# A change to a kernel

A Trainium2 kernel in raw Bass. Each change is traced through the code before it is run; then its result is given, and at the end why.

## The inputs

From the reference program:

~~~python
D_MODEL = 1024
BATCH = 1
SEQ = 512
DEPTH = 1
POOL_WINDOWS = (2, 4, 8, 16)
POOL_GROUPS = len(POOL_WINDOWS)
POOL_GROUP_W = 128
POOL_W = POOL_GROUPS * POOL_GROUP_W
N_HEADS = 8
HEAD_DIM = 64
N_KV_GROUPS = 2
HEADS_PER_GROUP = N_HEADS // N_KV_GROUPS
ATTN_W = N_HEADS * HEAD_DIM
KV_W = N_KV_GROUPS * HEAD_DIM
N_KV_SLOTS = 6
N_NSA_BRANCHES = 3
CMP_BLOCK = 32
CMP_STRIDE = 16
CMP_HIDDEN = 128
SEL_BLOCK = 64
N_SELECT = 16
WINDOW = 512
QUERY_CHUNK = 16
ROPE_THETA = 500000.0
ROT_DIM = HEAD_DIM // 4
N_MERGE = 2
D_FF = 2816
CONV_WIDTH = 3
IN_W = POOL_W + ATTN_W + N_KV_SLOTS * KV_W + N_HEADS * N_NSA_BRANCHES + N_MERGE * D_MODEL
RMS_EPS = 1e-6
NEG_INF = -1e30
SEL_FORCE = 1e9
DEPTH_2 = 2
CHUNK = 64
Q_BLOCK = 128
EPS = 1e-6
GLA_HEADS = 4
GLA_DK = 64
GLA_DV = 128
GLA_RANK = 16
GLA_TAU = 16.0
DSA_HEADS = 4
DSA_HD = 128
IDX_HEADS = 8
IDX_HD = 64
TOPK_MAX = 256
DIFF_HEADS = 4
DIFF_HD = 64
BR_W = 512
N_BRANCH = 3
N_IN = int(sum(SIZES))
F32 = jnp.float32
def setup_inputs(seed=0):
    out = dict(first_inputs(seed))
    for name, value in second_inputs(seed + 1).items():
        if name != "x":
            out[name + "_2"] = value
    return out
def setup_inputs(seed=0):
    import zlib
    import numpy as np
    out = dict(_drawn_inputs(seed))
    spreads = {}
    factors = {'q_norm_g': 8.0,
     'k_norm_g': 8.0,
     'conv_b': 8.0,
     'norm_g_2': 2.858,
     'gla_ba_2': 2.958,
     'gla_norm_g_2': 7.579,
     'dsa_qn_g_2': 8.0,
     'dsa_kn_g_2': 8.0,
     'diff_qn_g_2': 8.0,
     'diff_kn_g_2': 8.0,
     'diff_lq1_2': 3.294,
     'diff_lk1_2': 8.0,
     'diff_lk2_2': 8.0}
    for name, (base, spread) in spreads.items():
        noise = np.random.default_rng([zlib.crc32(name.encode()), seed]).standard_normal(out[name].shape)
        drawn = base * np.exp(spread * noise) if base else spread * noise
        out[name] = jnp.asarray(drawn.astype(out[name].dtype))
    for name, factor in factors.items():
        out[name] = (out[name] * factor).astype(out[name].dtype)
    return out
~~~

## The kernel

This version passes the check below. Parts that the changes do not touch are left out, as marked.

~~~python
from contextlib import ExitStack
import numpy as np
import concourse.bass as bass
from concourse import mybir
F32 = mybir.dt.float32
F32R = mybir.dt.float32r
BF16 = mybir.dt.bfloat16
I32 = mybir.dt.int32
ALU = mybir.AluOpType
ACT = mybir.ActivationFunctionType
AX = mybir.AxisListType
P = 128
S = 512
D = 1024
KT = D // P
QT = S // P
# ... lines 17 to 31 left out
STEP = 384
EVEN = 13 * P
TRI = 1280
KOFF = (0, 512, 896, 1152)
# ... lines 36 to 62 left out
BLOCK2 = [("gki", 2, 2), ("iq", 2, 2), ("bq", 2, 2), ("bk", 2, 2), ("bv", 2, 2), ("bgate", 4, 2), ("bz", 2, 2),
          ("cq", 2, 2), ("ck", 2, 2), ("cv", 2, 2), ("bbr", 2, 4), ("cz", 2, 2), ("cgate", 4, 2),
# ... lines 65 to 73 left out
WIDE = ("gki", "bq", "bk", "bv", "cq", "ck", "cv", "cz", "gv", "gz")
# ... lines 75 to 83 left out
def section(name, l=None):
    if l is None:
        return POS1[name]
    c, n, t, per = POS2[name]
    return CHUNKS1 + CHUNKS2 * l + c, n, TILES1 + TILES2 * l + t, per
def two_block_kernel(nc, x_in, pos_in, w_in, vec_in, cst_in, msk_in, cmpw_in, small_in, out):
    with ExitStack() as ctx:
        def sb(name, shape, dt):
            return ctx.enter_context(nc.sbuf_tensor(name, shape, dt))
        def sem(name):
            return ctx.enter_context(nc.semaphore(name))
# ... lines 95 to 103 left out
        work = sb("work", [P, 15360], F32)
# ... lines 105 to 107 left out
        work_r = nc.alloc_sbuf_tensor_at("work_r", [P, 15360], F32R, offset=work_at)
# ... lines 109 to 117 left out
        po = [ctx.enter_context(nc.psum_tensor(f"po{i}", [P, S], F32)) for i in range(2)]
# ... lines 119 to 126 left out
        def rv(at, *dims):
            n = int(np.prod(dims))
            v = split[:, at:at + n]
            if len(dims) == 2:
                v = v.rearrange("p (a b) -> p a b", a=dims[0])
            elif len(dims) == 3:
                v = v.rearrange("p (a b c) -> p a b c", a=dims[0], b=dims[1])
            return v
# ... lines 135 to 142 left out
        mm_done, a_free = sem("mm_done"), sem("a_free")
        evac = sem("evac")
# ... lines 145 to 150 left out
        gain_in, zeros_in, w_zero = sem("gain_in"), sem("zeros_in"), sem("w_zero")
        vec_rest = sem("vec_rest")
        w_first, w_half, sq_two, msk_done = sem("w_first"), sem("w_half"), sem("sq_two"), sem("msk_done")
        xg_hi, xg_lo = sem("xg_hi"), sem("xg_lo")
        sq_ready, sq_acc, ss_done, root_ready = sem("sq_ready"), sem("sq_acc"), sem("ss_done"), sem("root_ready")
        inv_ready, inv_spread, t_ready = sem("inv_ready"), sem("inv_spread"), sem("t_ready")
        h_free, nrm_hi, nrm_lo = sem("h_free"), sem("nrm_hi"), sem("nrm_lo")
        ik_scaled, vn_in = sem("ik_scaled"), sem("vn_in")
        post = sem("post")
        rope_red, rope_sin = sem("rope_red"), sem("rope_sin")
        cmp_in, blk_ready, hid_done, hid_out = sem("cmp_in"), sem("blk_ready"), sem("hid_done"), sem("hid_out")
        kvc_done = sem("kvc_done")
        hid_silu, hid_turned = sem("hid_silu"), sem("hid_turned")
# ... lines 164 to 169 stand in the diff
        pool_in, pool_mm, poolw_in = sem("pool_in"), sem("pool_mm"), sem("poolw_in")
        part_hi = sem("part_hi")
        ff_conv, ff_silu, ff_prod, ff_hi = sem("ff_conv"), sem("ff_silu"), sem("ff_prod"), sem("ff_hi")
        ff_lo = sem("ff_lo")
        sum_made, sum_high, sum_low, a_split = sem("sum_made"), sem("sum_high"), sem("sum_low"), sem("a_split")
        seven_done, seven_kept, seven_read = sem("seven_done"), sem("seven_kept"), sem("seven_read")
        ik_turned, ik_out = sem("ik_turned"), sem("ik_out")
        ix_parts, ix_done, ix_relu = sem("ix_parts"), sem("ix_done"), sem("ix_relu")
        x_ready = sem("x_ready")
        y_ready, y_lo, m_lo = sem("y_ready"), sem("y_lo"), sem("m_lo")
        lam_in, lam_sum, lam_exp = sem("lam_in"), sem("lam_sum"), sem("lam_exp")
        o_done, pool_out = sem("o_done"), sem("pool_out")
        wa2_hi, wa2_lo, alr_split = sem("wa2_hi"), sem("wa2_lo"), sem("alr_split")
# ... lines 183 to 221 left out
        def three(out_ap, a, b, start, stop):
            (ah, al), (bh, bl) = a, b
            nc.tensor.matmul(out_ap, ah, bh, start=start, stop=False)
            nc.tensor.matmul(out_ap, ah, bl, start=False, stop=False)
            return nc.tensor.matmul(out_ap, al, bh, start=False, stop=stop)
# ... lines 227 to 239 left out
        def pe_tile(pe, t, par, product):
            if not (isinstance(t, int) and t < 2):
                pe.wait_ge(evac, t - 1)
            product(pp[par]).then_inc(mm_done, 1)
        def pe_fm(pe, name, l, h, kt, cols, ready=None, late=None, only=None, first=0, chunks=2):
            c0, n, t0, per = section(name, l)
            par0, slot0 = par_of(name, l)
            def body(j):
                for k in range(min(chunks, n)):
# ... lines 249 to 252 left out
                    if late is not None and isinstance(j, int) and 2 * j + k == 0:
                        t = t0
                        for part in late:
                            for m in range(per):
# ... lines 257 to 265 left out
                                for x in part:
# ... lines 267 to 269 left out
                                    last = three(pp[(par0 + k * per + m) % 2][:, :], (wh[:, x, cc], wl[:, x, cc]),
                                                 (h[0][:, x, :], h[1][:, x, :]), x == late[0][0], x == late[1][-1])
                                if part is late[1]:
                                    last.then_inc(mm_done, 1)
                        continue
                    for m in range(per):
                        t = t0 + (2 * j + k) * per + m
                        def product(bank):
# ... lines 278 to 282 left out
                            for x in range(kt):
                                cc = slice(m * P, m * P + P)
                                last = three(bank[:, :], (wh[:, x, cc], wl[:, x, cc]),
# ... lines 286 to 292 left out
        def pe_tm(pe, name, l, cols):
            c0, n, t0, per = section(name, l)
            par0, slot0 = par_of(name, l)
            for k in range(n):
# ... lines 297 to 299 left out
                for i in range(QT):
                    def product(bank):
                        for x in range(KT):
                            tt = slice(i * P, i * P + P)
                            last = three(bank[:, 0:cols], (hhi[:, x, tt], hlo[:, x, tt]),
# ... lines 305 to 307 left out
        def pe_tile_part(pe, name, l, n, part, parts):
# ... lines 309 to 320 left out
            if part == parts - 1:
                last.then_inc(mm_done, 1)
# ... lines 323 to 325 left out
        def act_tiles(act, name, l, evacuate, only=None):
            c0, n, t0, per = section(name, l)
            par0, slot0 = par_of(name, l)
            def body(j):
                for k in range(min(2, n)):
                    for m in range(per):
                        t = t0 + (2 * j + k) * per + m
                        act.wait_ge(mm_done, t + 1)
# ... lines 334 to 344 left out
        def dve_next(dve, name, l, after=None):
# ... lines 346 to 382 left out
        def dve_last(dve, n, t, bank):
            dve.wait_ge(mm_done, t + 1)
# ... lines 385 to 415 left out
        def pe_raw(pe, n, name, l, j, step, width=P):
# ... lines 417 to 425 left out
            if m == 0 and step == 0:
# ... lines 427 to 431 left out
                last = three(bank, (wh[:, KT - 1, cc], wl[:, KT - 1, cc]), (hhi[:, KT - 1, :], hlo[:, KT - 1, :]), False, True)
# ... lines 433 to 436 left out
            for x in range(KT if m > 0 else 0):
                last = three(pp[(par0 + j) % 2][0:width, :], (wh[:, x, cc], wl[:, x, cc]), (hhi[:, x, :], hlo[:, x, :]),
# ... lines 439 to 441 left out
            last.then_inc(mm_done, 1)
# ... lines 443 to 456 left out
        def act_swap(act, n, k):
            if k < KT - 1:
                act.wait_ge(h_free, 7 * n + k + 1)
            else:
                act.wait_ge(mm_done, swap_tile(n) + 1)
# ... lines 462 to 538 left out
        t_at = [(split_f, split, 8192 + 1024 * i) for i in range(3)] + [(work, work_r, 14336)]
        t_f, t_lo_r = [four(f, at, 256) for f, _, at in t_at], [four(r, at, 256) for _, r, at in t_at]
        t_hi_r = [four(work_r, 8192 + 1024 * i, 256) for i in range(4)]
        raw_q, hi_q, lo_q, low_f = [[[w[:, 1, :].rearrange("p (k n) -> p k n", k=KT)[:, 4 * x:4 * x + 4, P * m:P * m + P]
                                      for x in range(2)] for m in range(2)] for w in (wraw, whi, wlo, wlo_f)]
        s_f = [low_f[1][0]] + [four(work, 4096 + 512 * (2 * i + 1), P) for i in range(1, 4)]
        s_lo_r = [lo_q[1][0]] + [four(work_r, 4096 + 512 * (2 * i + 1), P) for i in range(1, 4)]
        s_hi_r = [hi_q[1][0]] + [four(work_r, 4096 + 512 * 2 * i, P) for i in range(1, 4)]
        S_ORDER = (1, 0, 3, 2)
        bank_1, bank_2, bank_3, bank_4, bank_5, bank_6 = (b[:, 0:256] for b in (pt[0], pt[1], ps[0], ps[1], po[1], po[0]))
        bank_7 = bank_1
        def seven_no(r, k):
            return (0, 0, ROUNDS[1] // 2)[r] + k // 2
        pt_r = [[rv(2560 * b + TRI * y, TRI) for y in range(2)] for b in range(2)]
# ... lines 553 to 558 stand in the diff
        mw = [rv(1024, 2 * KT * S).rearrange("p (x y s) -> p y x s", y=2, s=S)[:, y, :, :] for y in range(2)]
        yn = [rv(1024, 4, S), rv(3072, 4, S)]
        MW_X = (4, 5, 6, 7, 0, 1, 2, 3)
        merged = wv(0, KT, S)
        q_tm_l, k_tm_l, c_f = wv(4096, 4, S), wv(6144, 4, S), wv(8192, 4, S)
        relu_f = [wv(10240 + 512 * b, S) for b in range(4)]
        sc_f = [None, wv(12800, 256), wv(13056, 384), wv(13440, S)]
        selm = wv(13952, 640).bitcast(BF16)
        iw_f, ik_f = wv(14592, 4, 8), wv(14624, S)
        inv8 = stat[:, 56:60]
        iqr = [rv(2048 * y, 4, S) for y in range(2)]
        ikr = [rv(4096 + 512 * y, 512) for y in range(2)]
        z_b, cq_tm, ck_tm, z_c = xT[:, 0:4, :], xT[:, 4:8, :], wv(4096, 4, S), wv(6144, 4, S)
        o_tm, osq_f = xT[:, 4:8, :], wv(14848, S)
# ... lines 573 to 576 left out
        ya = [rv(7168 + 2048 * y, 4, S) for y in range(2)]
        gq_f, kd_f, za_f, la_f = wv(6144, 2, S), wv(7168, 4, 256), wv(8192, 4, 256), wv(9216, 4, 256)
        gv_f, gk_f = wv(10240, 4, S), gki[:, :, 0:256]
        alr_s, wa2_s = rv(9216, S), rv(9728, 256)
        st_f = [wv(12288 + 256 * b, 2, P) for b in range(4)]
        la_r, sufr = [rv(4096 + 1024 * y, 1024) for y in range(2)], rv(6144, P)
        dec_f = wv(14848, 2, 8)
        ln_ss, ln_root, ln_inv = nst[:, 0:64], nst[:, 104:168], nst[:, 168:232]
        r1 = [nst[:, 232 + 4 * b:236 + 4 * b] for b in range(2)]
        def sq_c(x):
            return wv(10240 + 512 * x, S) if x < 4 else wv(13312 + 512 * (x - 4), S)
        nmx = [stat[:, 4 * b:4 * b + 4] for b in range(2)]
        rsum = [stat[:, 8 + 4 * b:12 + 4 * b] for b in range(2)]
        rcp = [stat[:, 16 + 4 * b:20 + 4 * b] for b in range(2)]
        lam, nlam = stat[:, 24:32], stat[:, 32:34]
        def p_of(base, b):
# ... lines 593 to 604 stand in the diff
            return slice(64 * kv, 64 * kv + 2 * N_CMP)
        def pe_scores(pe, u, i, q, k, rows):
            w = P * (i + 1)
            if 4 * u + i >= 2:
                pe.wait_ge(ex_done, 4 * u + i - 1)
            bank = ps[i % 2]
            three(bank[:, 0:w], [x[rows, i * P:i * P + P] for x in q], [x[rows, 0:w] for x in k], True,
                  True).then_inc(sc_ready, 1)
        def mask_chunk(block):
            nc.vector.memset(block[0:CH, CH:P], NEG)
        def mask_causal(block):
            nc.vector.tensor_tensor(block, block, msk[:, M_TRI:M_TRI + P], ALU.add)
        def dve_max(dve, u, i):
            dve.wait_ge(sc_ready, 4 * u + i + 1)
# ... lines 619 to 634 left out
        def p_buf(s, g):
            return wv(P1 + TRI * (2 * (s % 2) + g), TRI)
# ... lines 637 to 646 left out
        def diff_turns(s, u):
            return (u,) if s == 4 else ((), (0,), (1,), (2, 3))[u]
# ... lines 649 to 655 left out
        def pe_score_pair(pe, s, i):
# ... lines 657 to 659 left out
            elif s >= 2 and i == 2:
                pe.wait_ge(pt_hi, 8 * (s - 1))
                pe.wait_ge(pt_lo, 8 * (s - 1))
# ... lines 663 to 724 left out
        def turned(s, g, kb, i):
            return p_buf(s, g)[:, OFF[i] + kb * P:OFF[i] + kb * P + P]
        def pe_turn_pair(pe, s, kbs):
            if kbs[0] == 0:
# ... lines 729 to 731 left out
            n = 8 * s + 2 * kbs[0]
            for g in range(2):
                if n >= 2:
                    pe.wait_ge((pt_hi, pt_lo)[g], n)
                for kb in kbs:
                    for i in range(kb, QT):
                        at = (i - kb) * P + (turn_at(kb) if len(kbs) > 1 else 0)
                        last = nc.tensor.transpose(pt[g][:, at:at + P],
                                                   p_buf(s, g)[:, OFF[i] + kb * P:OFF[i] + kb * P + P], ident)
                last.then_inc(tr_done, len(kbs))
        def act_pt_pair(act, s, kbs):
            act.wait_ge(tr_done, 8 * s + 2 * kbs[0] + len(kbs))
            for kb in kbs:
                for i in range(kb, QT):
                    at = (i - kb) * P + (turn_at(kb) if len(kbs) > 1 else 0)
                    last = nc.scalar.activation(turned(s, 0, kb, i), pt[0][:, at:at + P], ACT.Copy)
            last.then_inc(pt_hi, 2 * len(kbs))
        def dve_pt_pair(dve, s, kbs):
            dve.wait_ge(tr_done, 8 * s + 2 * kbs[0] + 2 * len(kbs))
            for kb in kbs:
                for i in range(kb, QT):
                    at = (i - kb) * P + (turn_at(kb) if len(kbs) > 1 else 0)
                    last = nc.vector.tensor_copy(turned(s, 1, kb, i), pt[1][:, at:at + P])
            last.then_inc(pt_lo, 2 * len(kbs))
        def pe_pv_pair(pe, s, kb):
# ... lines 757 to 763 left out
            pe.wait_ge(pt_hi, 8 * s + 2 * kb + 2)
            pe.wait_ge(pt_lo, 8 * s + 2 * kb + 2)
            for i in range(kb, QT):
                for g in range(2):
                    at = P * b + 64 * g
                    last = nc.tensor.matmul(po[g][y_rows(g), i * P:i * P + P], v32[:, kb, at:at + 64], turned(s, g, kb, i),
                                            start=(b + kb + i == 0), stop=False)
                    if kb == QT - 1:
                        last.then_inc(pv_done, 1)
            if kb == QT - 1 and b == 1:
# ... lines 774 to 776 left out
                for g in range(2):
                    nc.tensor.matmul(po[g][y_rows(g), :], vc_z(t)[:, 64 * g:64 * g + 64], ct_f[g], start=False,
                                     stop=True).then_inc(o_done, 1)
        def act_pt(act, v, kb):
            w = S - P * kb
            act.wait_ge(tr_done, 4 * v + kb + 1)
            nc.scalar.activation(pt_r[v % 2][0][:, KOFF[kb]:KOFF[kb] + w], pt[kb % 2][:, 0:w],
                                 ACT.Copy).then_inc(pt_hi, 1)
        def dve_pt(dve, v, kb):
            w = S - P * kb
            dve.wait_ge(pt_hi, 4 * v + kb + 1)
            nc.vector.tensor_tensor(pt_r[v % 2][1][:, KOFF[kb]:KOFF[kb] + w], pt[kb % 2][:, 0:w],
                                    pt_r[v % 2][0][:, KOFF[kb]:KOFF[kb] + w].bitcast(F32),
                                    ALU.subtract).then_inc(pt_lo, 1)
        def pe_pv(pe, v, kb, vals, bank, start, stop):
            pe.wait_ge(pt_lo, low_no(v) + kb + 1)
            w = S - P * kb
            last = three(bank[:, kb * P:S], [x[:, kb, :] for x in vals],
                         [x[:, KOFF[kb]:KOFF[kb] + w] for x in pt_r[v % 2]], start, stop)
            if kb == QT - 1:
                last.then_inc(pv_done, 1)
        def split_pool(pool, parts, src):
            nc.gpsimd.tensor_copy(parts[0], src)
            pool.drain()
            return nc.gpsimd.tensor_tensor(parts[1], src, parts[0].bitcast(F32), ALU.subtract)
# ... lines 802 to 813 left out
        def act_branch(act, name, l, post0, branch, also=None):
            c0, n, t0, per = section(name, l)
            par0, slot0 = par_of(name, l)
            for k in range(n):
                for m in range(4):
                    tt = 4 * k + m
                    act.wait_ge(mm_done, t0 + tt + 1)
# ... lines 821 to 826 left out
        def pe_branch(pe, name, l, operand, ready, chunks=None, tiles=range(4)):
            c0, n, t0, per = section(name, l)
            par0, slot0 = par_of(name, l)
            for k in chunks or range(n):
# ... lines 831 to 833 left out
                for m in tiles:
                    def product(bank):
# ... lines 836 to 839 left out
                        for x in range(4):
                            cc = slice(m * P, m * P + P)
                            last = three(bank[:, :], (wh[:, x, cc], wl[:, x, cc]), (y[0][:, x, :], y[1][:, x, :]),
# ... lines 843 to 845 left out
        def act_out(act, name, l, dst, norm):
            c0, _, t0, _ = section(name, l)
            par0, slot0 = par_of(name, l)
            for n in range(KT):
                if n < 7:
                    act.wait_ge(mm_done, t0 + n + 1)
# ... lines 852 to 881 left out
        U1 = 16
# ... lines 883 to 885 left out
        def pe_tm_tile(pe, name, l, n, first=0, end=KT, ready=None):
# ... lines 887 to 894 left out
            for x in range(first, end):
                if ready is not None:
                    ready(x)
                last = three(pp[(par0 + n) % 2][:, 0:256], (hhi[:, x, tt], hlo[:, x, tt]), (wh[:, x, :], wl[:, x, :]),
                             x == 0, x == KT - 1)
            if end == KT:
                last.then_inc(mm_done, 1)
        def act_tm_tile(act, name, l, n, dst, func=ACT.Copy, convert=True):
            c0, _, t0, _ = section(name, l)
            par0, slot0 = par_of(name, l)
            act.wait_ge(mm_done, t0 + n + 1)
# ... lines 906 to 913 left out
        def wide_bank(name, l, i):
            par0, _ = par_of(name, l)
            return po[i] if name in FOUR_BANKS and i < 2 else pp[(par0 + i) % 2]
        def pe_wide(pe, name, l, p, first=0, end=4, ready=None):
# ... lines 918 to 933 left out
            if end == 4 and half == 1:
                last.then_inc(mm_done, 1)
            if end == 4 and half == 0 and i == QT - 1:
                last.then_inc(a_free, 1)
        def act_wide(act, name, l, i, dst, func=ACT.Copy):
            act.wait_ge(mm_done, section(name, l)[2] + i + 1)
# ... lines 940 to 968 left out
        def pe_turn(pe, v, kb, src):
            if kb == 0:
                pe.wait_ge(p_ready, v - U1 + PAIRS + 1)
            pe.wait_ge(pt_lo, low_no(v) + kb - 1)
            for i in range(kb, QT):
                last = nc.tensor.transpose(pt[kb % 2][:, (i - kb) * P:(i - kb + 1) * P],
                                           src[:, OFF[i] + kb * P:OFF[i] + kb * P + P], ident)
            last.then_inc(tr_done, 1)
        def turn_bank(kbs, kb):
            if len(kbs) > 1:
                return pt[0][:, turn_at(kb):turn_at(kb) + P * (QT - kb)]
            return pt[kb % 2][:, 0:P * (QT - kb)]
        def pe_turn_attn(pe, l, v, s, kbs):
            if kbs[0] == 0:
# ... lines 983 to 991 stand in the diff
                                               attn(s)[:, STEP * i + kb * P:STEP * i + kb * P + P], ident)
            last.then_inc(tr_done, len(kbs))
# ... lines 994 to 1006 stand in the diff
            w = P * (2 + p // 4)
            at = 2 * P * (p // 2) if p < 4 else 0
            return (ps, pt)[p % 2][g][:, at:at + w]
        def dots_done(l, p, g):
            return 24 * l + (4 * (p % 2) + 4 if p < 4 else 2 * p + g + 1)
        def pe_dots(pe, l, p):
            i, hp, e = 1 + p // 4, p % 4, 24 * l + 2 * p
            w = P * (i + 1)
            if p == 0:
                pe.wait_ge(ix_parts, l + 1)
            if e >= 4 and p not in (2, 3):
                pe.wait_ge(ix_relu, e - 2)
            for x, y in ((0, 0), (0, 1), (1, 0)):
# ... lines 1020 to 1045 left out
                                                   op0=ALU.mult, op1=ALU.add).then_inc(ix_acc, 1)
        def dve_topk(dve, i):
            m8 = stat[:, 48:56]
            w, sc = P * (i + 1), sc_f[i]
            dve.drain()
            nc.vector.memset(sc[0:64, w - CH:w], NEG)
            for _ in range(TOPK // 8):
                dve.drain()
                nc.vector.max(m8, sc)
                dve.drain()
                nc.vector.match_replace(sc, m8, sc, TAKEN)
            dve.drain()
            nc.vector.tensor_scalar(selm[:, OFF[i]:OFF[i] + w], sc, TAKEN, NEG, ALU.is_gt,
                                    ALU.mult)
# ... lines 1060 to 1066 stand in the diff
                for g in range(2):
                    rows = y_rows(g)
                    last = nc.tensor.matmul(diff_bank(s, i, g)[:, at:at + w], qr[s % 2][x][rows, i * P:i * P + P],
                                            kr[s % 2][y][rows, 0:w], start=(x + y == 0 and i != 1),
                                            stop=(x == 1 and i != 0))
                    if x == 1 and i != 0:
                        last.then_inc(sc_ready, 2 if i == 1 else 1)
        def act_exp_diff(act, l, s, rows):
            n = 4 * (U1 + 12 * l + 4) + 8 * s
            for g in range(2):
                act.wait_ge(mx_ready, n + bank_no(rows[0], g))
                for i in rows:
                    w, c = P * (i + 1), 2 * i + g
                    dst = p2_f[i] if g else attn(s)[:, STEP * i:STEP * i + w]
                    nc.scalar.activation(dst, diff_bank(s, i, g)[:, SC_AT[i]:SC_AT[i] + w], ACT.Exp, bias=pnmx[s % 2][:, c:c + 1],
                                         accum_out=psum_[s % 2][:, c:c + 1]).then_inc(ex_done, 1)
        def dve_combine(dve, l, s, i):
            w = P * (i + 1)
            dve.wait_ge(ex_done, 4 * (U1 + 12 * l + 4) + 8 * s + ex_no(i, 1))
# ... lines 1086 to 1091 left out
            p1 = attn(s)[:, STEP * i:STEP * i + w]
# ... lines 1093 to 1121 left out
        def key_bank(s):
            return po[1] if s < 2 else po[0]
        T_LAYER = 24
        D_BANKS = (po[0], po[1], ps[0], ps[1])
        GLA_OUT = {4: (0, 1, 2, 3), 8: (4, 5, 6, 7)}
        def pe_layer(pe, l):
# ... lines 1128 to 1153 left out
            tb, v0, u0 = T_LAYER * l, U1 + 8 * l, U1 + 12 * l
            pe.wait_ge(ln_fin, 2 * l + 1)
            pe_t(pe, po[0], q_tm_l[:, 0, :])
            pe_t(pe, po[1], k_tm_l[:, 0, :])
            pe_tile_part(pe, "bz", l, 3, 0, 1)
            pe.wait_ge(ix_relu, 24 * l + 24)
            for s in range(4 + 1):
                if s < 4:
                    pe.wait_ge(t_lo, tb + 2 * s + 2)
                for i in range(QT):
                    if s < 4:
                        pe_scores(pe, u0 + s, i, qr[s % 2], kr[s % 2], slice(0, P))
                    pe_wide(pe, ("cq", "ck", "cv")[s // 2], l, 4 * (s % 2) + i, 0, 2)
                    if s >= 2 and i == 0:
                        pe_pv(pe, v0 + s - 2, 3, vr[s % 2], po[s % 2], False, True)
                    if s >= 1 and i >= 1:
# ... lines 1170 to 1173 left out
                        pe_pv(pe, v0 + s - 1, i - 1, vr[(s - 1) % 2], po[(s - 1) % 2], i == 1, False)
                    if s >= 1:
                        pe_turn(pe, v0 + s - 1, i, p_of(P_DSA, (s - 1) % 2))
                    if s < 3 and i == 1:
                        if s == 2:
                            pe.wait_ge(y_ready, 4 * l + 1)
                        pe_t(pe, po[s % 2], q_tm_l[:, s + 1, :])
# ... lines 1181 to 1184 left out
                    pe_wide(pe, ("cq", "ck", "cv")[s // 2], l, 4 * (s % 2) + i, 2, 4)
            pe_pv(pe, v0 + 3, 3, vr[1], po[1], False, True)
            for p in range(4, 8):
                pe_wide(pe, "cv", l, p)
            pe_branch(pe, "bbr", l, lambda k: yr, y_parts(pe, l))
            pe.wait_ge(y_ready, 4 * l + 4)
            for p in range(6):
                pe_wide(pe, "cz", l, p)
            tb, v0 = tb + 8, v0 + 4
            pe.wait_ge(ln_fin, 2 * l + 2)
            pe_t(pe, ps[0], cq_tm[:, 0, :])
            pe_t(pe, ps[1], ck_tm[:, 0, :])
            for p in range(6, 8):
                pe_wide(pe, "cz", l, p)
            for s in range(4 + 1):
                if s < 4:
# ... lines 1201 to 1207 stand in the diff
                        pe_tile_part(pe, "cgate", l, 2 * s + i // 2, 2 * (i % 2), 4)
# ... lines 1209 to 1219 stand in the diff
                        if s == 2:
                            pe.wait_ge(o_turned, 4 * l + 1)
                        pe_t(pe, po[s % 2], cq_tm[:, s + 1, :])
                    if s < 3 and i == 2:
                        if s > 0:
                            pe.wait_ge(t_lo, tb + 2 * s + 3)
                        pe_t(pe, key_bank(s), ck_tm[:, s + 1, :])
                    if s < 4:
# ... lines 1228 to 1237 stand in the diff
            last.then_inc(z_done, 1)
            for p in range(4, 8):
                pe_wide(pe, "gv", l, p)
            pe_tile_part(pe, "gq", l, 0, 0, 1)
            for x in range(4):
                pe.wait_ge(y_scaled, 8 * l + x + 1)
                pe_t(pe, D_BANKS[x], o_tm[:, x, :])
            pe_tile_part(pe, "gq", l, 1, 0, 1)
            pe.wait_ge(g_la, l + 1)
            pe.wait_ge(t_lo, tb + 12)
            for hp in range(2):
                for i in range(QT):
                    nc.tensor.matmul(po[0][:, 8 * hp + 2 * i:8 * hp + 2 * i + 2], la_f[:, i, hp * P:hp * P + P],
# ... lines 1251 to 1293 left out
        def act_layer(act, l):
            n0 = 2 + l
            act_after_first(act, "gki", l)
            for i in range(QT):
                act.wait_ge(mm_done, section("gki", l)[2] + i + 1)
# ... lines 1299 to 1304 left out
            def query_high(n):
                act.wait_ge(mm_done, t0 + n + 1)
# ... lines 1307 to 1340 left out
            for i in range(QT):
                act_wide(act, "bv", l, i, c_f[:, i, :])
# ... lines 1343 to 1347 left out
            tb, v0, u0 = T_LAYER * l, U1 + 8 * l, U1 + 12 * l
            c0, _, t0, _ = section("bz", l)
            par0, slot0 = par_of("bz", l)
            for n in range(4):
                if n == 3:
                    act_t(act, tb, qr[0][0], po[0], col(V_DQ + l))
                    act_t(act, tb + 1, kr[0][0], po[1], col(V_DK + l))
                act.wait_ge(mm_done, t0 + n + 1)
# ... lines 1356 to 1358 left out
            for s in range(4 + 1):
                for i in range(QT):
                    if s < 4:
                        if i == 0 and s >= 2:
                            act.wait_ge(tr_done, 4 * (v0 + s - 2) + 4)
                        act_exp(act, u0 + s, i, p_of(P_DSA, s % 2))
                    if s >= 1:
                        if i == 0:
                            act.wait_ge(pv_done, v0 + s - 2)
                        act_pt(act, v0 + s - 1, i)
                    if s < 3 and i == 1:
                        act_t(act, tb + 2 * s + 2, qr[(s + 1) % 2][0], po[s % 2], col(V_DQ + l))
                    if s < 3 and i == 2:
                        act_t(act, tb + 2 * s + 3, kr[(s + 1) % 2][0], key_bank(s), col(V_DK + l))
                    name, p = ("cq", "ck", "cv")[s // 2], 4 * (s % 2) + i
# ... lines 1374 to 1376 left out
                    if half == 1 and s == 4:
                        act.wait_ge(v_in, 4 * l + 4)
                        act_wide(act, name, l, t, c_f[:, t, :])
# ... lines 1380 to 1383 left out
            act.wait_ge(pv_done, v0 + 3)
# ... lines 1385 to 1387 left out
            act_after_first(act, "cv", l)
            for x in range(2, 4):
                nc.scalar.activation(sq_c(x), cq_tm[:, x, :], ACT.Square).then_inc(ln_sq, 1)
                act_wide(act, "cv", l, x, c_f[:, x, :])
            act_after_second(act, "cv", l)
            act_branch(act, "bbr", l, POST_BR(l, 0), br2_f, lambda tt: tt < 4 and nc.scalar.activation(
# ... lines 1394 to 1399 left out
            tb, v0 = tb + 8, v0 + 4
# ... lines 1401 to 1407 left out
            for s in range(4 + 1):
                for i in range(QT):
                    if s < 4:
                        if i == 0 and s >= 2:
                            act.wait_ge(tr_done, 4 * (v0 + s - 2) + 4)
# ... lines 1413 to 1416 left out
                    if s >= 1 and diff_turns(s, i):
                        act_turned_attn(act, v0 + s - 1, s - 1, diff_turns(s, i))
                    if s < 3 and i == 1:
                        act_t(act, tb + 2 * s + 2, qr[(s + 1) % 2][0], po[s % 2], col(V_CQ + l))
                    if s < 3 and i == 2:
                        act_t(act, tb + 2 * s + 3, kr[(s + 1) % 2][0], key_bank(s), col(V_CK + l))
                    if s < 4 and i % 2 == 1:
                        m = 2 * s + i // 2
                        act.wait_ge(mm_done, t0 + m + 1)
# ... lines 1426 to 1431 left out
                    if s == 4 and i >= 2:
                        if i == 2:
                            act.wait_ge(pv_done, v0 + 3)
                        act_wide(act, "gv", l, i - 2, gv_f[:, i - 2, :])
            act.wait_ge(pv_done, v0 + 4)
# ... lines 1437 to 1455 left out
            for n in range(2):
                act.wait_ge(mm_done, t0 + n + 1)
# ... lines 1458 to 1466 left out
            nc.scalar.activation(dec_f, po[0][:, 0:16].rearrange("p (a b) -> p a b", a=2), ACT.Exp,
# ... lines 1468 to 1505 left out
            else:
                c0, _, t0, _ = section("wout2", l)
                par0, slot0 = par_of("wout2", l)
                for n in range(KT - 1):
                    act.wait_ge(mm_done, t0 + n + 1)
# ... lines 1511 to 1515 left out
        def act_o(act, t):
            for g in range(2):
                act.wait_ge(o_done, 2 * t + g + 1)
                nc.scalar.activation(q_f[y_rows(g), t, :], po[g][y_rows(g), :], ACT.Copy).then_inc(o_out, 1)
# ... lines 1520 to 1543 left out
        def dve_layer(dve, l):
# ... lines 1545 to 1587 left out
            tb, v0, u0 = T_LAYER * l, U1 + 8 * l, U1 + 12 * l
            dve_t(dve, tb, qr[0], po[0], col(V_DQ + l))
            dve_t(dve, tb + 1, kr[0], po[1], col(V_DK + l))
            c0, slot0 = section("cq", l)[0], par_of("cq", l)[1]
            for s in range(4 + 1):
                for i in range(QT):
# ... lines 1594 to 1601 left out
                    if s >= 1:
                        dve_pt(dve, v0 + s - 1, i)
                    if s < 3 and i == 1:
                        dve_t(dve, tb + 2 * s + 2, qr[(s + 1) % 2], po[s % 2], col(V_DQ + l))
# ... lines 1606 to 1612 left out
            c0, slot0 = section("cv", l)[0], par_of("cv", l)[1]
# ... lines 1614 to 1623 left out
            dve_branch(dve, "bbr", l, 0, key_sums)
# ... lines 1625 to 1632 left out
            tb, v0 = tb + 8, v0 + 4
            dve_t(dve, tb, qr[0], ps[0], col(V_CQ + l))
            dve_t(dve, tb + 1, kr[0], ps[1], col(V_CK + l))
            for s in range(4 + 1):
                for i in range(QT):
                    if s < 4:
                        if s == 1 and i == 0:
                            dve_combine(dve, l, 0, 3)
                        if s == 0 and i == 1:
                            dve_t(dve, tb + 2, qr[1], po[0], col(V_CQ + l))
                        if s > 0 and i == 1:
                            dve_combine(dve, l, s, 0)
                        for rows in by_bank(diff_rows(s, i)):
                            dve_masked_max_pair(dve, 4 * (U1 + 12 * l + 4) + 8 * s, diff_bank, s, rows, mask_chunk)
                        if s == 0 and i == 0:
                            for row in range(3):
                                dve_combine(dve, l, s, row)
                            cz = section("cz", l)[0] + 1
                            dve_conv(dve, cz + 2, cz % 2)
                        if s > 0 and i == 1:
                            dve_combine(dve, l, s, 1)
                        if s > 0 and i == 2:
# ... lines 1655 to 1660 stand in the diff
                        dve_t(dve, tb + 2 * s + 2, qr[(s + 1) % 2], po[s % 2], col(V_CQ + l))
                    if s < 3 and i == 2:
                        dve_t(dve, tb + 2 * s + 3, kr[(s + 1) % 2], key_bank(s), col(V_CK + l))
                    if s == 2 and i == 3:
                        dve.wait_ge(wa2_hi, l + 1)
                        nc.vector.tensor_tensor(wa2_s[64:96, :], wa2_f[64:96, :], wa2_s[64:96, :].bitcast(F32),
                                                ALU.subtract).then_inc(wa2_lo, 1)
                    if s >= 2 and i == 3:
                        dve_o_sum(dve, l, s - 2)
                    if 1 <= s <= 3 and i == 2 or s == 4 and i == 0:
                        dve_conv(dve, section("cgate", l)[0] + s + 1, (section("cgate", l)[0] + s + 1) % 2)
            c0, slot0 = section("gv", l)[0], par_of("gv", l)[1]
            dve_o_diff(dve, l, 3)
# ... lines 1674 to 1745 left out
            else:
# ... lines 1747 to 1752 left out
                dve.wait_ge(mm_done, t0 + KT)
# ... lines 1754 to 1762 left out
        def dve_y_dsa(dve, l, s):
            dve.wait_ge(pv_done, U1 + 8 * l + s + 1)
            nc.vector.tensor_tensor(z_b[:, s, :], po[s % 2][:, :], z_b[:, s, :], ALU.mult).then_inc(y_ready, 1)
        def dve_o_diff(dve, l, s):
            dve.wait_ge(pv_done, U1 + 8 * l + 4 + s + 1)
            nc.vector.tensor_tensor(o_tm[:, s, :].rearrange("p (a d) -> p a d", a=QT),
                                    po[s % 2][:, :].rearrange("p (a d) -> p a d", a=QT),
# ... lines 1770 to 1774 left out
        def pool_layer(pool, l):
            p0 = PART1 + PART_LAYER * l
            v0 = U1 + 8 * l
            pool_squares(pool, 2 + l)
            def v_ring(v):
                pool.wait_ge(pv_done, v - 1)
                s = v % 4
                split_pool(pool, vr[s % 2], c_f[:, :, s * P:s * P + P]).then_inc(v_in, 1)
# ... lines 1783 to 1787 left out
            pool.wait_ge(w_lo, c0 + 1)
            for k in range(-1, 12):
                low_part(c0 + k + 2)
                if k == 6:
                    pool.wait_ge(evac, section("bgate", l)[2])
                    v_ring(v0)
                if k == 7:
                    v_ring(v0 + 1)
            v_ring(v0 + 2)
            v_ring(v0 + 3)
            pool.wait_ge(pv_done, v0 + 4)
            for rows in (slice(0, 32), slice(64, 96)):
                nc.gpsimd.tensor_copy(alr_s[rows, :], alr_f[0:32, :])
                pool.drain()
# ... lines 1802 to 1807 stand in the diff
                nc.gpsimd.tensor_tensor(osq_f, o_tm[:, s, :], o_tm[:, s, :], ALU.mult).then_inc(o_sq, 1)
                o3 = o_tm[:, s, :].rearrange("p (a d) -> p a d", a=QT)
# ... lines 1810 to 1815 stand in the diff
                pool.wait_ge(o_sum, 8 * l + 4 + i)
                nc.gpsimd.tensor_tensor(gsq_f, a_f[:, i, :], a_f[:, i, :], ALU.mult).then_inc(o_sq, 1)
            pool.wait_ge(evac, section("agate", l)[2])
            for i in range(QT):
                nc.gpsimd.tensor_tensor(a_f[:, i, :], a_f[:, i, :], z_a[:, i, :], ALU.mult).then_inc(o_gated, 1)
            for x in range(KT):
                pool.wait_ge(part_hi, p0 + 9 + x + 1)
                nc.gpsimd.tensor_tensor(mr[1][:, x, :], merged[:, x, :], mr[0][:, x, :].bitcast(F32),
                                        ALU.subtract).then_inc(m_lo, 1)
            if l == LAYERS - 1:
                stage_end(pool, "pool")
        def pe_seven(pe, r, k):
            name = f"up{r}"
            c, n = section(name)[0] + k, seven_no(r, k)
# ... lines 1830 to 1840 left out
            def product(bank, w, h):
                for x in range(4):
                    last = three(bank, (w[0][:, x, :], w[1][:, x, :]), (h[0][:, x, :], h[1][:, x, :]), x == 0, x == 3)
# ... lines 1844 to 1855 left out
            product(bank_4, quarter(1, 1), (t_hi_r[3], t_lo_r[3])).then_inc(mm_done, 2)
# ... lines 1857 to 1868 left out
        def act_down(act, r):
            c0, n, t0, per = section(f"down{r}")
            par0, slot0 = par_of(f"down{r}", None)
            for k in range(n):
                for m in range(per):
                    t = t0 + per * k + m
                    act.wait_ge(mm_done, t + 1)
# ... lines 1876 to 1898 left out
        def pool_weight_sums(pool, r, k):
# ... lines 1900 to 1902 left out
            pool.wait_ge(mm_done, t0 + 2 * (k - 1))
# ... lines 1904 to 1927 left out
        def act_up_pair(act, r, k):
# ... lines 1929 to 1932 left out
            act.wait_ge(mm_done, t0 + 2 * k + 1)
# ... lines 1934 to 1936 left out
            act.wait_ge(mm_done, t0 + 2 * k + 2)
# ... lines 1938 to 1944 left out
            act.wait_ge(mm_done, t0 + 2 * k + 4)
# ... lines 1946 to 1953 left out
        def _(pe):
# ... lines 1955 to 1958 left out
            def front(n, x):
                wh, wl = weights(n // 2, KT, 256)
                cc = slice(n % 2 * P, n % 2 * P + P)
                bank = (po[0], po[1], pp[0], pp[1])[n]
                return three(bank[:, :], (wh[:, x, cc], wl[:, x, cc]), (hhi[:, x, :], hlo[:, x, :]), x == 0, x == KT - 1)
            banks = (po[0], po[1], pp[0], pp[1])
# ... lines 1965 to 1986 left out
            for n in range(4):
# ... lines 1988 to 1995 left out
                last.then_inc(mm_done, 1)
# ... lines 1997 to 2040 left out
            for b in range(2):
                pe.wait_ge(tm_fin, 2 + b)
                for i in range(QT):
                    last = nc.tensor.transpose(po[b][:, i * P:i * P + P], k_tm[:, i, b * P:b * P + P], ident)
# ... lines 2045 to 2114 left out
        def _(act):
# ... lines 2116 to 2140 left out
            for n in range(4):
                act.wait_ge(mm_done, t0 + n + 1)
                nc.scalar.activation(u_f[:, n, :], (po[0], po[1], pp[0], pp[1])[n][:, :], ACT.Copy).then_inc(evac, 1)
# ... lines 2144 to 2153 left out
            for n in range(2):
# ... lines 2155 to 2157 left out
                act.wait_ge(mm_done, t0 + n + 1)
# ... lines 2159 to 2203 left out
            def value_and_gate(n):
                act.wait_ge(mm_done, section("vsg")[2] + n + 1)
# ... lines 2206 to 2216 left out
            for b in range(2):
                act.wait_ge(tk_done, b + 1)
                nc.scalar.activation(kr[b][0], po[b][:, :], ACT.Copy, scale=col(V_KG + 1 + b)).then_inc(tk_hi, 1)
# ... lines 2220 to 2237 left out
            def merge1_tile(tt):
                act.wait_ge(mm_done, section("merge1")[2] + tt + 1)
# ... lines 2240 to 2243 left out
            for s in range(PAIRS + 1):
                for i in range(QT):
# ... lines 2246 to 2259 left out
                    if s < PAIRS and i % 2 == 1 and (s, i) != (PAIRS - 1, 3) or s == PAIRS and i == 0:
                        m = 2 * s + i // 2 if s < PAIRS else 15
                        act.wait_ge(mm_done, t0 + m + 1)
                        if m == 15:
                            act.wait_ge(pv_done, 2 * PAIRS - 2)
# ... lines 2265 to 2313 left out
            for r in range(3):
                c0, n, t0, per = section(f"up{r}")
                par0 = par_of(f"up{r}", None)[0]
                for k in range(ROUNDS[r]):
# ... lines 2318 to 2321 left out
                    act.wait_ge(mm_done, t0 + 2 * k + 1)
# ... lines 2323 to 2331 left out
                    act.wait_ge(mm_done, t0 + 2 * k + 2)
# ... lines 2333 to 2420 left out
        def _(dve):
# ... lines 2422 to 2550 left out
            for b in range(2):
                dve.wait_ge(tk_hi, b + 1)
                nc.vector.scalar_tensor_tensor(out=kr[b][1], in0=po[b][:, :], scalar=col(V_KG + 1 + b),
# ... lines 2554 to 2635 left out
            for r in range(3):
# ... lines 2637 to 2642 left out
                for k in range(ROUNDS[r]):
# ... lines 2644 to 2654 left out
                    if seven:
                        n = seven_no(r, k)
                        (g0, g1), (v0, v1) = [[f[:, half] for half in HALVES] for f in (gp, vl)]
# ... lines 2658 to 2662 left out
                        nc.vector.tensor_tensor(v0, g1, bank_6, ALU.add)
                        dve.drain()
                        dve.wait_ge(seven_done, 6 * n + 4)
                        nc.vector.tensor_tensor(g1, v0, bank_5, ALU.add)
# ... lines 2667 to 2678 left out
                    if seven:
                        dve.wait_ge(seven_done, 6 * n + 6)
                        nc.vector.tensor_tensor(v0, v0, bank_7, ALU.add)
                        dve.drain()
                        nc.vector.tensor_tensor(v1, v0, bank_5, ALU.add).then_inc(evac, 1)
                        dve.wait_ge(mm_done, t0 + 2 * k + 2)
                        nc.vector.tensor_tensor(v0, v0, bank_4, ALU.subtract).then_inc(seven_read, 1)
# ... lines 2686 to 2707 left out
        def _(pool):
# ... lines 2709 to 2726 left out
            split_pool(pool, qr[0], q_f[:, 0, :]).then_inc(ring_in, 1)
            pool.wait_ge(tm_fin, 4)
            nc.gpsimd.tensor_copy(v32, v_f).then_inc(vn_in, 2)
            def q_parts(t):
# ... lines 2731 to 2733 left out
                split_pool(pool, qr[t % 2], q_f[:, t, :]).then_inc(ring_in, 1)
# ... lines 2735 to 2744 left out
            for x in range(2):
                split_pool(pool, [y[:, x, :] for y in yp], u_f[:, x, :]).then_inc(yp_lo, 1)
# ... lines 2747 to 2769 left out
        assert len(set(stage_no.values())) == 1, stage_no
# ... lines 2771 to 2943 left out
~~~

## The check

Each version is built for the chip and then run in the instruction-level simulator with its race detector on. The run must end, and the outputs must be finite and agree with the reference within bounds. A version can fail by a data race, a semaphore race, a deadlock, NaN or inf, wrong values, a read of memory that it has not written, or a refusal by the build. The simulator fills memory that was never written with NaN and refuses most reads of bytes that still belong to an earlier tile.

## Change 1, to the kernel above

~~~diff
--- before.py
+++ after.py
@@ -164,6 +164,7 @@
         sc_ready, mx_ready, ex_done = sem("sc_ready"), sem("mx_ready"), sem("ex_done")
         tr_done, pt_hi, pt_lo, pv_done = sem("tr_done"), sem("pt_hi"), sem("pt_lo"), sem("pv_done")
         o_out, ring_in, v_in = sem("o_out"), sem("ring_in"), sem("v_in")
+        diff_v = sem("diff_v")
         cs_ready, cs_sub, cs_exp, cs_p = sem("cs_ready"), sem("cs_sub"), sem("cs_exp"), sem("cs_p")
         ct_done, ct_out = sem("ct_done"), sem("ct_out")
         yp_hi = sem("yp_hi")
@@ -553,6 +554,8 @@
         qr = [[rv(5120 + 1024 * b + 512 * y, 512) for y in range(2)] for b in range(2)]
         kr = [[rv(7168 + 1024 * b + 512 * y, 512) for y in range(2)] for b in range(2)]
         vr = [[rv(9216 + 1024 * b + 512 * y, 4, P) for y in range(2)] for b in range(2)]
+        diff_low = [rv(TRI * b, TRI) for b in range(2)]
+        diff_parts = [[rv(2560 + 1024 * b + 512 * y, 4, P) for y in range(2)] for b in range(2)]
         yr = [rv(0, 4, S), rv(2048, 4, S)]
         yp = [rv(5120, 4, S), rv(7168, 4, S)]
         mr = [rv(0, 2 * KT * S).rearrange("p (x y s) -> p y x s", y=2, s=S)[:, y, :, :] for y in range(2)]
@@ -593,12 +596,13 @@
             return wv(base + TRI * b, TRI)
         def attn(s):
             return wv(10240 + EVEN * (s % 2), EVEN)
-        def turned_attn(s, kb):
-            p = attn(s)[:, P * kb + STEP * kb:]
+        def attn_high(s):
+            return work_r[:, 10240 + EVEN * (s % 2):10240 + EVEN * (s % 2) + EVEN]
+        def turned_attn(p, kb):
+            p = p[:, P * kb + STEP * kb:]
             return bass.AP(p.tensor, p.offset, [p.ap[0], [STEP, QT - kb], [1, P]])
         def low_no(v):
-            l = (v - U1) // 8
-            return 4 * (U1 + 4 * l + v - U1 - 8 * l)
+            return 4 * v
         P1, P_DSA = 10240, 10240
         h = (hhi, hlo)
         def hid_rows(kv):
@@ -983,9 +987,9 @@
                 pe.wait_ge(p_ready, v - U1 + PAIRS + 1)
                 if s < 3:
                     pe.wait_ge(ex_done, 4 * (U1 + 12 * l + 4) + 8 * s + 14)
-                pe.wait_ge(pt_hi, 4 * v)
+                pe.wait_ge(pt_lo, 4 * v)
             else:
-                pe.wait_ge(pt_hi, 4 * v + kbs[0] - 1)
+                pe.wait_ge(pt_lo, 4 * v + kbs[0] - 1)
             for kb in kbs:
                 for i in range(kb, QT):
                     last = nc.tensor.transpose(turn_bank(kbs, kb)[:, (i - kb) * P:(i - kb + 1) * P],
@@ -994,13 +998,24 @@
         def act_turned_attn(act, v, s, kbs):
             act.wait_ge(tr_done, 4 * v + kbs[-1] + 1)
             for kb in kbs:
-                nc.scalar.activation(turned_attn(s, kb), turn_bank(kbs, kb).rearrange("p (i m) -> p i m", m=P),
+                nc.scalar.activation(turned_attn(attn_high(s), kb), turn_bank(kbs, kb).rearrange("p (i m) -> p i m", m=P),
                                      ACT.Copy).then_inc(pt_hi, 1)
-        def pe_pv_tm(pe, v, s, kb, bank):
-            pe.wait_ge(pt_hi, 4 * v + kb + 1)
+        def dve_turned_attn(dve, v, s, kbs):
+            for kb in kbs:
+                dve.wait_ge(pt_hi, 4 * v + kb + 1)
+                low = diff_low[s % 2][:, KOFF[kb]:KOFF[kb] + S - P * kb].rearrange("p (i m) -> p i m", m=P)
+                nc.vector.tensor_tensor(low, turn_bank(kbs, kb).rearrange("p (i m) -> p i m", m=P), turned_attn(attn(s), kb),
+                                        ALU.subtract).then_inc(pt_lo, 1)
+        def pe_pv_tm(pe, l, v, s, kb, bank):
+            if kb == 0:
+                pe.wait_ge(diff_v, 4 * l + s + 1)
+            pe.wait_ge(pt_lo, 4 * v + kb + 1)
+            values = diff_parts[s % 2]
             for i in range(kb, QT):
-                last = nc.tensor.matmul(bank[:, i * P:i * P + P], attn(s)[:, STEP * i + kb * P:STEP * i + kb * P + P],
-                                        c_f[:, kb, s * P:s * P + P], start=(kb == 0 and i == 0), stop=(kb == QT - 1))
+                low = KOFF[kb] + P * (i - kb)
+                turned = (attn_high(s)[:, STEP * i + kb * P:STEP * i + kb * P + P], diff_low[s % 2][:, low:low + P])
+                last = three(bank[:, i * P:i * P + P], turned, [y[:, kb, :] for y in values], kb == 0 and i == 0,
+                             kb == QT - 1)
             if kb == QT - 1:
                 last.then_inc(pv_done, 1)
         def dot_bank(p, g):
@@ -1060,7 +1075,7 @@
         def pe_score_diff(pe, l, s, i):
             n, w, at = 4 * (U1 + 12 * l + 4) + 8 * s + 2 * i, P * (i + 1), SC_AT[i]
             if i == 2 and s >= 2:
-                pe.wait_ge(pt_hi, 4 * (U1 + 8 * l + 4 + s - 1))
+                pe.wait_ge(pt_lo, 4 * (U1 + 8 * l + 4 + s - 1))
             elif i in (0, 3):
                 pe.wait_ge(ex_done, n)
             for x, y in ((0, 0), (0, 1), (1, 0)):
@@ -1201,7 +1216,7 @@
                     pe.wait_ge(t_lo, tb + 2 * s + 2)
                 for i in range(QT):
                     for kb in diff_values(s, 0) if i == 0 else ():
-                        pe_pv_tm(pe, v0 + s - 2, s - 2, kb, po[s % 2])
+                        pe_pv_tm(pe, l, v0 + s - 2, s - 2, kb, po[s % 2])
                     if s < 4:
                         for row in diff_rows(s, i):
                             pe_score_diff(pe, l, s, row)
@@ -1209,11 +1224,9 @@
                     else:
                         pe_wide(pe, "gv", l, i, 0, 2)
                     for kb in diff_values(s, i) if s >= 1 and i > 0 else ():
-                        if kb == 0 and s == 1:
-                            pe.wait_ge(evac, section("cv", l)[2] + 4)
                         if kb == 0 and s == 4:
                             pe.wait_ge(o_turned, 4 * l + 2)
-                        pe_pv_tm(pe, v0 + s - 1, s - 1, kb, po[(s - 1) % 2])
+                        pe_pv_tm(pe, l, v0 + s - 1, s - 1, kb, po[(s - 1) % 2])
                     if s >= 1 and diff_turns(s, i):
                         pe_turn_attn(pe, l, v0 + s - 1, s - 1, diff_turns(s, i))
                     if s < 3 and i == 1:
@@ -1228,10 +1241,10 @@
                         pe_tile_part(pe, "cgate", l, 2 * s + i // 2, 2 * (i % 2) + 1, 4)
                     else:
                         pe_wide(pe, "gv", l, i, 2, 4)
-            pe_pv_tm(pe, v0 + 3, 3, 3, po[1])
+            pe_pv_tm(pe, l, v0 + 3, 3, 3, po[1])
             pe.wait_ge(wa2_lo, l + 1)
             pe.wait_ge(alr_split, l + 1)
-            pe.wait_ge(pt_hi, 4 * (v0 + 4))
+            pe.wait_ge(pt_lo, 4 * (v0 + 4))
             for i in range(QT):
                 last = nc.tensor.matmul(pt[i // 2][:, 256 * (i % 2):256 * (i % 2) + 256], alr_s[0:96, i * P:i * P + P],
                                         wa2_s[0:96, :], start=True, stop=True)
@@ -1655,6 +1668,8 @@
                             dve_combine(dve, l, s, 2)
                         if s > 0 and i == 3:
                             dve_combine(dve, l, s, 3)
+                    if s >= 1 and diff_turns(s, i):
+                        dve_turned_attn(dve, v0 + s - 1, s - 1, diff_turns(s, i))
                     if s >= 2 and i == 0:
                         dve_o_diff(dve, l, s - 2)
                     if 0 < s < 3 and i == 1:
@@ -1802,6 +1817,13 @@
             nc.gpsimd.tensor_tensor(alr_s[32:64, :], alr_f[0:32, :], alr_s[0:32, :].bitcast(F32), ALU.subtract)
             pool.drain().then_inc(alr_split, 1)
             pool_y(pool, l, p0 + 5)
+            def diff_values_in(s):
+                if s >= 2:
+                    pool.wait_ge(pv_done, v0 + 4 + s - 1)
+                split_pool(pool, diff_parts[s % 2], c_f[:, :, s * P:s * P + P]).then_inc(diff_v, 1)
+            pool.wait_ge(mm_done, section("bbr", l)[2] + 8)
+            for s in range(2):
+                diff_values_in(s)
             def gated(s):
                 pool.wait_ge(o_turned, 4 * l + s + 1)
                 pool.wait_ge(o_sum, 8 * l + s)
@@ -1810,6 +1832,8 @@
                 nc.gpsimd.tensor_tensor(o3, o3, z_c[:, :, s * P:s * P + P], ALU.mult).then_inc(o_gated, 1)
             c0 = section("cgate", l)[0]
             for s in range(4):
+                if s < 2:
+                    diff_values_in(s + 2)
                 gated(s)
             for i in range(QT):
                 pool.wait_ge(go_out, 8 * l + 2 * i + 2)
~~~

### Trace

1. Hunks in order.
- Hunk 1 adds semaphore `diff_v`.
- Hunk 2 adds `diff_low` (split 0..2560) and `diff_parts` (split 2560..4608).
- Hunk 3 adds `attn_high` (the f32r alias of `attn`), gives `turned_attn` a pattern argument, and makes `low_no(v)` equal `4 * v`.
- Hunk 4 moves the waits of `pe_turn_attn` from `pt_hi` to `pt_lo`.
- Hunk 5 makes ACT write `attn_high`, adds `dve_turned_attn` (reads `pt`, writes `diff_low`, increments `pt_lo`), and turns `pe_pv_tm` into three products with a `diff_v` wait.
- Hunk 6 moves the row 2 score wait to `pt_lo`.
- Hunks 7 to 9 pass `l`, drop the `evac` wait, and move the wait before the `pt` matmuls to `pt_lo`.
- Hunk 10 places `dve_turned_attn` in the DVE loop.
- Hunks 11 and 12 add `diff_values_in` on Pool.

2. Counts of `pt_lo`. `U1` is 16, so block 1 leaves 64. The old formula gave 4*(v-4l), because the differential heads added nothing. Each layer now adds 16 in DSA and 16 in the differential phase. For l=0, DSA ends at 80 and the differential heads at 96. For l=1, v0=24 and 4*24=96. The new `low_no` matches for v=16, 19, 24 and 27.

3. Counts of `diff_v`. Pool adds one per head, four per layer, and PE waits for `4 * l + s + 1`: 1..4, then 5..8. Only Pool increments it. In `split_pool` the copy is drained before the subtract that carries the increment, so both parts are present.

4. Is `c_f` complete when Pool reads it, now that the `evac` wait is gone? Pool waits for `mm_done` at `section("bbr", l)[2] + 8`. bbr has 2 chunks of 4 tiles, so this is its last tile. The shared tile helper waits for `evac` at t-1, which for the last bbr tile is past cv's four evacuations. Whether `pe_branch` calls it is in left-out lines, but ACT issues the cv copies before the bbr evacuations that free its two alternating banks. This closes.

5. Split overlap. `yr` covers 0..4096 and `pt_r` 0..5120. PE's last reads of their DSA contents come no later than bbr. Pool writes after bbr's last tile, and DVE writes only after a differential transpose, which follows bbr on PE. The Trainium skill's TensorE page has matmuls complete in program order. `qr` starts at 5120 and `alr_s` at 9216, both outside. `la_r` starts at 4096 and overlaps `diff_parts[1][1]` (4096..4608). Its data derives from matmuls that PE issues after the last `pe_pv_tm`, so it is ordered.

6. Reuse of `diff_parts`. With Pool's `v0 = U1 + 8 * l`, head 2 waits for `pv_done` v0+5 and head 3 for v0+6. Head 0 raises the count to v0+5 and head 1 to v0+6. Correct.

7. Reuse of `diff_low`. DVE turns head 2 at (s=3, i=1). At (2,0) `dve_o_diff(dve, l, s - 2)` already waited for head 0's last product. Head 3 is turned at (4,0), after `dve_o_diff` of head 1 at (3,0). Closed.

8. Patterns and operands. For kb=1 the high pattern starts at 128+384=512 and steps 384. Block i=2 stands at 2*384+128=896, which is 512+384. For kb=3 it starts at 1536 and ends at 1664=`EVEN`. Low offsets are `KOFF` 0, 512, 896, 1152 with widths 512, 384, 256, 128, ending at 1280. DVE has one PSUM input and one SBUF input and writes f32r. PE reads values written through f32r names. `start` is set once per output bank, at kb=0, i=0, so later column blocks overwrite on clear bits and then add.

9. Can the new DVE wait close a cycle? By (s,1) DVE has taken the maxima of rows 0 to 2, before `dve_turned_attn`. ACT then finishes its exponentials and the turned copy. PE's turn needs `p_ready` of head s-1, and its combines end by (s,0). The next `pe_t` needs `o_turned`, given at (2,0). At (s,2), `t_lo` needs the `dve_t` of (s,1), which follows a turn that can finish. At (4,0), the head 3 turn does not need `dve_o_diff` of head 2. Pool's head 3 split follows `gated(0)`, whose `o_turned` comes at (2,0). The exact trips of `diff_values` and `diff_rows` are left out; the printed waits show no cycle.

10. Banks of the turns. For s=1..3, `diff_turns` gives (0,), (1,), (2,3) at i=1, 2, 3. Turn 0 uses `pt[0]` and turn 1 `pt[1]`. For (2,3), `turn_bank` returns `pt[0][:, turn_at(kb):...]` for both, so blocks 2 and 3 share one 2 KiB bank. PE waits for `pt_lo` 4v+1 before writing there, which covers DVE's read of block 0. PE writes against readers are ordered.

11. What of the two readers of that shared bank? Take l=0, s=1, i=3, so v=20. PE signals after both blocks, raising `tr_done` to 84. ACT waits for `4 * v + kbs[-1] + 1` = 84, then runs two activations: block 2 raises `pt_hi` to 83 and block 3 raises it to 84. ACT waits for nothing between them.

12. DVE runs `for kb in kbs: dve.wait_ge(pt_hi, 4 * v + kb + 1)`. For kb=2 it needs only 83. It then reads block 2 from `pt[0]`, all 128 partitions, while ACT's block 3 activation reads other columns of `pt[0]`. Does something else hold one back? ACT waits for no `pt_lo`, and the wait for 84 comes only before DVE's second subtraction. No line orders the two.

13. Are disjoint columns or two reads harmless? The Trainium skill's PSUM page says that ScalarE and VectorE on the same bank and quadrant collide, reads against reads included and at disjoint columns too, and that the readers mostly get wrong data. So this is a PSUM bank conflict. It recurs for s=2 and 3 and in the second layer.

14. Other turns. At s=4, block 0 is in `pt[0]` and block 1 in `pt[1]`. Block 2 returns to `pt[0]` only after `pt_lo` 4v+1. DSA's `dve_pt` handles one block per bank after `pt_hi`. `dve_pt_pair` reads `pt[1]` while ACT reads `pt[0]`. The conflict is confined to the (2,3) pair.

15. Weighing. Counts, aliases, buffer reuse and queue order close. What remains is DVE's block 2 subtraction against ACT's block 3 copy in `pt[0]`, first met at head 0's last turn. ACT goes straight on to block 3 as DVE is released, so overlap is likely. The remaining doubt is whether the detector counts two reads of one bank. The forecast is a race report for a PSUM bank conflict.

Verdict before the run: it fails with a data race (chance of passing: 36 in 100).

### Result

The version read memory that it had not written, or went out of bounds.

~~~text
RuntimeError: Attempt to read data for sbuf tensor work (id: 13) accessed memory that's potentially conflicting with
  - work_r_51 (line 108, 
~~~

## Trying a fix

The simulator refuses a read through `work` of bytes held by its alias `work_r`; the message is cut after "line 108", so the reading instruction is not shown. Hunk 5 makes ACT write the turned blocks through `attn_high(s)`, a slice of `work_r`. After `pt_hi`, `dve_turned_attn` reads those same bytes through `turned_attn(attn(s), kb)`, a slice of `work`. That argument is the slip: `split_pool` and `dve_pt` read an f32r part by its own name with `.bitcast(F32)`. The repair supplies that form. PE's transposes rightly keep `attn(s)`, since their blocks still hold combined values written in place. Steps 11 to 13 also hold: block 2's subtraction may meet ACT's block 3 copy in `pt[0]`, so the `pt_hi` wait must cover the whole turn.

~~~diff
--- before.py
+++ after.py
@@ -1003,8 +1003,8 @@
         def dve_turned_attn(dve, v, s, kbs):
             for kb in kbs:
-                dve.wait_ge(pt_hi, 4 * v + kb + 1)
+                dve.wait_ge(pt_hi, 4 * v + kbs[-1] + 1)
                 low = diff_low[s % 2][:, KOFF[kb]:KOFF[kb] + S - P * kb].rearrange("p (i m) -> p i m", m=P)
-                nc.vector.tensor_tensor(low, turn_bank(kbs, kb).rearrange("p (i m) -> p i m", m=P), turned_attn(attn(s), kb),
-                                        ALU.subtract).then_inc(pt_lo, 1)
+                nc.vector.tensor_tensor(low, turn_bank(kbs, kb).rearrange("p (i m) -> p i m", m=P),
+                                        turned_attn(attn_high(s), kb).bitcast(F32), ALU.subtract).then_inc(pt_lo, 1)
         def pe_pv_tm(pe, l, v, s, kb, bank):
             if kb == 0:
~~~

The subtraction now reads the high part by the name that wrote it, as float32, so the alias refusal should go. The longer wait adds no cycle: ACT's blocks 2 and 3 both depend only on `tr_done` 4v+4, and all increments stay as they were. The risks are `.bitcast` on the hand-built pattern, a simulator that claims the whole span of ACT's strided write and so refuses PE's next transpose of `attn(s)`, and an ordering in left-out lines. A pass is likelier than not. Chance of passing: 73 in 100.

The patched version passed the check.

The run confirms that the two edits together pass the check; neither was tested alone, and the patched version was not run on a chip. The name edit makes the read legal for the checker and leaves the same bytes read. The wait cures the `pt[0]` conflict of the (2, 3) turn and gives up DVE's block 2 subtraction beside ACT's block 3 copy. That the combined values are "written in place" rests on left-out lines of `dve_combine`.

## Why change 1 failed

The rule, from the message and the check's words, is that most reads of bytes last written under one tensor's name are refused under an overlapping one. In the passing kernel before the change, ACT wrote and PE read the turned weights through `attn(s)` alone, so one name served both.

On a chip the two names are the same bytes, and `pt_hi` orders the write before the read. The name fault therefore concerns only the checker, and the repair satisfies its bookkeeping. The wait for `kbs[-1] + 1` orders a separate PSUM conflict and does not bear on this message.

The trace in hindsight. Step 8 states nothing false here, but it leaves a gap. It says "PE reads values written through f32r names" and stops at PE. It never put the same question to the third operand of the DVE subtraction, `turned_attn(attn(s), kb)`. Step 15 went wrong: it said that aliases close, and it forecast a race report as the outcome. The diff printed both names, and the neighbouring `dve_pt` shows the form needed.

Steps 10 to 13 found a different fault, and they hold: the patched version does not have it, since DVE waits for 84. No run shows whether the checker would have reported it. Even so, block 0's read comes at turn (0,), before the pair (2, 3), so the ranking in step 15 was wrong.

To carry over. When a change moves a write to an aliased tensor such as `work_r`, check every reader of those bytes, on each engine, for the name it reads under. Let each read the writer's view, with a `bitcast` only where it needs another dtype.
